# A change to a kernel

A Trainium2 kernel in Tile. Each change is traced through the code before it is run; then its result is given, and at the end why.

## The inputs

From the reference program:

~~~python
D_MODEL = 1024
BATCH = 1
SEQ = 512
DEPTH = 1
HG_HEADS = 4
HG_HEAD_K = 128
HG_HEAD_V = 128
HG_KEY = HG_HEADS * HG_HEAD_K
HG_VAL = HG_HEADS * HG_HEAD_V
GLA_HEADS = 4
GLA_HEAD_K = 64
GLA_HEAD_V = 128
GLA_KEY = GLA_HEADS * GLA_HEAD_K
GLA_VAL = GLA_HEADS * GLA_HEAD_V
GLA_GATE_RANK = 16
GLA_GATE_NORMALIZER = 16.0
MIX_WIDTH = HG_VAL + GLA_VAL
IN_SPLITS = (HG_KEY, HG_KEY, HG_VAL, HG_VAL, GLA_KEY, GLA_KEY, GLA_VAL, GLA_GATE_RANK, GLA_VAL)
IN_WIDTH = sum(IN_SPLITS)
CHUNK = 64
PEER_HEADS = 8
PEER_N_KEYS = 128
PEER_N_EXPERTS = PEER_N_KEYS * PEER_N_KEYS
PEER_QUERY_DIM = 256
PEER_HALF = PEER_QUERY_DIM // 2
PEER_TOPK = 16
PEER_BLOCK = 128
EPS = 1e-6
D_MIX = D_MODEL
HEAD_DIM = 64
RET_WIDTH = D_MIX // 2
SB_WIDTH = D_MIX - RET_WIDTH
N_RET_HEADS = RET_WIDTH // HEAD_DIM
N_SB_HEADS = SB_WIDTH // HEAD_DIM
RET_CHUNK = 128
SB_BLOCK = 128
ROPE_BASE = 10000.0
IN_COLS = 4 * RET_WIDTH + 3 * SB_WIDTH
N_KEYS = 128
N_EXPERTS = N_KEYS * N_KEYS
def setup_inputs(seed=0):
    out = dict(first_inputs(seed))
    for name, value in second_inputs(seed + 1).items():
        if name != "x":
            out[name + "_2"] = value
    return out
def setup_inputs(seed=0):
    import zlib
    import numpy as np
    out = dict(_drawn_inputs(seed))
    spreads = {}
    factors = {'hg_lower_logits': 3.486,
     'hg_norm_g': 2.736,
     'sb_q_gain_2': 2.977,
     'sb_k_gain_2': 3.081,
     'gla_norm_g': 3.164,
     'norm2_g': 2.691}
    for name, (base, spread) in spreads.items():
        noise = np.random.default_rng([zlib.crc32(name.encode()), seed]).standard_normal(out[name].shape)
        drawn = base * np.exp(spread * noise) if base else spread * noise
        out[name] = __import__('jax').numpy.asarray(drawn.astype(out[name].dtype))
    for name, factor in factors.items():
        out[name] = (out[name] * factor).astype(out[name].dtype)
    return out
~~~

## The kernel

This version passes the check below. Parts that the changes do not touch are left out, as marked.

~~~python
from contextlib import ExitStack
from itertools import zip_longest
import numpy as np
import concourse.bacc as bacc
import concourse.bass as bass
import concourse.tile as tile
from concourse import mybir
from concourse.bass_utils import run_bass_kernel_spmd
F32 = mybir.dt.float32
F32R = mybir.dt.float32r
F16 = mybir.dt.float16
I32 = mybir.dt.int32
U32 = mybir.dt.uint32
AF = mybir.ActivationFunctionType
ALU = mybir.AluOpType
AX = mybir.AxisListType
PSUM = bass.MemoryType.PSUM
DRAM = bass.MemoryType.DRAM
T = 512
NT = 4
D = 1024
NK = 8
EPS = 1e-6
NE = 128
SPANS = (64, 32, 16, 8, 4, 2, 1)
STAIR = ((0, 1, 16), (1, 1, 8), (2, 1, 5), (3, 1, 4), (4, 1, 3), (5, 3, 2), (8, 8, 1))
NCAND = sum(n * m for _, n, m in STAIR)
GRP = 2
NEARLY = 28
NHELD = 0
FRONT = 4
MLAG = 1
QY = 1
NG = 3
P3A = 1
UV = 1
LQ2 = 20
YK = 2
EB = 4
DEF = 0
UNT = 3
LP2 = 4
HGP = (0, 1, 2)
ADA = (8, 7, 7)
ADA0 = 0
SHB = (0,)
HALVES = ((0, 512), (512, 1024))
S1 = 2
YR = 2
YS = 2
YH = 1
LP0 = 4
OB = 5
SLAB = 32
RAW = 4
XB = 8
MP1 = 1
MP2 = 2
SY = 0
SZ = 1
GB = 3
GATE = 2.0 ** 15
# ... lines 63 to 66 left out
SB = 1
SPE = 0
SHP = 3
RP_ACT = (0, 1)
PICK_MM = (45, 30, 30) + 8 * (27,) + (54,)
QUAD_MM = 13
LAST_MM = 8
PK = 2
LAG = 3
DOT = 2
POOL_L = 1
POOL_EQ = 9
PQ0 = 0
GEND = 6
VD = 2
TD = T - 128
class K:
    def __init__(self, ctx, tc, a):
        self.tc, self.nc, self.a = tc, tc.nc, a
        nc = self.nc
        self.const = ctx.enter_context(tc.tile_pool(name="const", bufs=1))
        self.strm = ctx.enter_context(tc.tile_pool(name="strm", bufs=2))
        self.ps = ctx.enter_context(tc.tile_pool(name="ps", bufs=2, space=PSUM))
        self.dram = ctx.enter_context(tc.tile_pool(name="dram", bufs=1, space=DRAM))
        c = self.const
        self.ident = c.tile([128, 128], F32, name="ident")
        nc.scalar.dma_start(self.ident, a["c_ident"])
        self.iota = c.tile([128, 128], F32, name="iota")
        nc.gpsimd.iota(self.iota, pattern=[[1, 128]], base=0, channel_multiplier=0,
                       allow_small_or_imprecise_dtypes=True)
        self.mhalf = c.tile([128, 1], F32, name="mhalf")
        nc.vector.memset(self.mhalf, -0.5)
        self.XH = c.tile([128, NK, T], F32R, name="XH")
        self.XL = c.tile([128, NK, T], F32R, name="XL")
    def mm_tile(self, name, shape=(128, 512), tag="mm"):
        return self.ps.tile(list(shape), F32, name=name, tag=tag, bufs=4 if tag == "mm" else 2)
    def mm3(self, out, lH, lL, rH, rL, start, stop):
        mm = self.nc.tensor.matmul
        mm(out, lH, rH, start=start, stop=False)
        mm(out, lH, rL, start=False, stop=False)
        mm(out, lL, rH, start=False, stop=stop)
    def split(self, H, L, src, engine=None):
        self.nc.scalar.activation(H, src, AF.Copy)
        return (engine or self.nc.vector).tensor_tensor(L, src, H.bitcast(F32), op=ALU.subtract)
    def ln_exp(self):
        self.nc.scalar.preload_act_table_set("natural_log_exp_and_others")
    def rstd(self, pool, y, n, name, eps=EPS):
        nc, g = self.nc, y.shape[1]
        sq = pool.tile([128, g, n], F32, name=name + "q", tag="rsq", bufs=1)
        nc.scalar.activation(sq, y, AF.Square)
        r = pool.tile([128, g], F32, name=name, tag=f"rs{g}", bufs=4)
# ... lines 118 to 120 left out
        else:
            e = eps if len(eps.shape) == 2 else r.rearrange("p (c h) -> p c h", c=eps.shape[1])
            nc.vector.scalar_tensor_tensor(e, e, 1.0 / n, eps, op0=ALU.mult, op1=ALU.add)
        nc.gpsimd.tensor_tensor(r, r, self.mhalf.to_broadcast([128, g]), op=ALU.pow)
        return r[:, :, None].to_broadcast([128, g, n])
    def turned(self, src, tag="mm", n=NT):
        p = self.mm_tile("tu", tag=tag)
        for c in range(n):
            self.nc.tensor.transpose(p[:, c * 128:(c + 1) * 128], src(c), self.ident)
        return p
    def square_mean(self, out, junk, src):
        self.nc.scalar.activation(junk, src, AF.Square, scale=1.0 / 32, accum_out=out)
    def turn(self, xn, t):
        nc, c = self.nc, slice(t * 128, (t + 1) * 128)
        for half in range(2):
            p = self.mm_tile("xt", tag="u")
            for b in range(4):
                k = 4 * half + b
                nc.tensor.transpose(p[:, b * 128:(b + 1) * 128], xn[:, k * 128:(k + 1) * 128], self.ident)
            p = p.rearrange("p (k t) -> p k t", k=4)
            H, L = (x[:, 4 * half:4 * half + 4, c] for x in (self.XH, self.XL))
            nc.scalar.activation(H, p, AF.Copy)
            nc.vector.tensor_tensor(L, p, H.bitcast(F32), op=ALU.subtract)
    def half_mean(self, pool, t, half):
        rs = pool.tile([128, 1], F32, name=f"rh{t}", tag="rrh", bufs=NT)
        j = pool.tile([128, D], F32, name="rsj", tag="rsj", bufs=1)
        self.square_mean(rs, j[:, :512], half)
        return rs
    def rms_rows(self, pool, t, row, gain, out=None, shift=None, known=None):
        nc = self.nc
        rs = pool.tile([128, 1], F32, name=f"rs{t}", tag="rrs", bufs=NT)
        j = pool.tile([128, D], F32, name="rsj", tag="rsj", bufs=1)
# ... lines 153 to 160 left out
        if out is None:
            out = pool.tile([128, D], F32, name=f"xn{t}", tag="xn", bufs=NT)
# ... lines 163 to 170 left out
class Steps:
    def __init__(self, gens=()):
        self.waiting, self.live, self.ready = list(gens), [], 0
    def add(self, gen):
        self.waiting.append(gen)
    def step(self):
        if self.waiting:
            self.live.append(self.waiting.pop(0))
        going = [g for g in self.live[::-1] if next(g, g) is not g][::-1]
        self.ready += len(self.live) - len(going)
        self.live = going
    def until(self, n=NT):
        while self.ready < n:
            self.step()
class Stream:
    def __init__(self, K_, srcs, on_pool=lambda n: False, own=None, count=0, bufs=0, start=RAW):
        self.K_, self.srcs, self.on_pool, self.own, self.count, self.own_bufs = K_, srcs, on_pool, own, count, bufs
        self.raw, self.part, self.at, self.cut, self.until = {}, {}, 0, 0, 0
        while self.at < min(start, len(srcs)):
            self.load()
    def load(self):
        n = self.at
        if n < len(self.srcs):
            self.raw[n] = self.K_.strm.tile([128, 1024], F32, name="sr", tag="raw", bufs=RAW)
            self.K_.nc.sync.dma_start(self.raw[n], self.srcs[n])
            self.at += 1
    def ready(self, n):
        K_, nc = self.K_, self.K_.nc
        while self.cut <= min(n, len(self.srcs) - 1):
            raw = self.raw.pop(self.cut)
            if self.cut < self.count:
                H, L = (self.own.tile([128, 1024], F32R, name=f"u{i}", tag="aw", bufs=self.own_bufs) for i in "HL")
            elif self.cut < self.until and self.cut % 3 == 2:
                H, L = (self.more.tile([128, 1024], F32R, name=f"u{i}", tag=f"m{i}", bufs=1) for i in "HL")
            else:
                H, L = (K_.strm.tile([128, 1024], F32R, name=f"u{i}", tag=f"s{i}", bufs=2) for i in "HL")
            nc.scalar.activation(H, raw, AF.Copy)
            (nc.gpsimd if self.on_pool(self.cut) else nc.vector).tensor_tensor(L, raw, H.bitcast(F32), op=ALU.subtract)
            self.part[self.cut] = H, L
            self.cut += 1
            self.load()
    def take(self, n, ahead=True):
        self.ready(n + ahead + (ahead and n + 2 < self.until))
        return self.part.pop(n)
class Filler:
    def __init__(self):
        self.items, self.at, self.gen = [], 0, None
    def add(self, gen, gate=lambda: True):
        self.items.append((gen, gate))
    def step(self):
        while self.at < len(self.items) and self.items[self.at][1]():
            if next(self.items[self.at][0], self) is not self:
                return True
            self.at += 1
        return False
    def run(self, count):
        for _ in range(count):
            if not self.step():
                return
    def need(self, item):
        while self.at <= item and self.step():
            pass
    def wait(self, item):
        self.need(item)
        while self.at <= item:
            yield
            self.need(item)
def weave(chains, filler, per, lag):
    live = []
    while chains or live:
        if chains and (not live or len(live) == 1 and live[0][1] >= lag):
            live.append([chains.pop(0), 0])
        for c in list(live):
            if next(c[0], c) is c:
                live.remove(c)
            c[1] += 1
            filler.run(per)
def columns(K_, ws, n, done):
    H, L = ws.take(n)
    p = K_.mm_tile("pc", tag="u")
    for k in range(NK):
        s = slice(k * 128, (k + 1) * 128)
        for i, (w, x) in enumerate(((H, K_.XH), (H, K_.XL), (L, K_.XH))):
            K_.nc.tensor.matmul(p, w[:, s], x[:, k, :], start=k == 0 and i == 0, stop=k == NK - 1 and i == 2)
            yield
    done(p)
def token_rows(K_, ws, n, XH, XL, tags, done, between=iter(()), steps=None, tail=False, order=range(NK)):
    outs = [K_.mm_tile(f"tr{t}", tag=tags[t]) for t in range(NT)]
    def part(u, t, w):
        for j in range(2):
            n, k = 2 * u + j, order[2 * u + j]
            s, c = slice(t * 128, (t + 1) * 128), slice(j * 512, (j + 1) * 512)
            K_.mm3(outs[t], XH[:, k, s], XL[:, k, s], w[0][:, c], w[1][:, c], n == 0, n == NK - 1)
        if u == 3:
            done(t, outs[t])
# ... lines 266 to 281 left out
    def __init__(self, K_, ws, n, XH, XL, order=range(NK)):
        self.K_, self.ws, self.n, self.XH, self.XL, self.order = K_, ws, n, XH, XL, order
    def parts(self, us):
        if 0 in us:
            self.outs = [self.K_.mm_tile(f"tr{t}") for t in range(NT)]
        for u in us:
            w = self.ws.take(self.n + u)
            for t in range(NT):
                s = slice(t * 128, (t + 1) * 128)
                for j in range(2):
                    c, k = slice(j * 512, (j + 1) * 512), self.order[2 * u + j]
                    self.K_.mm3(self.outs[t], self.XH[:, k, s], self.XL[:, k, s], w[0][:, c], w[1][:, c],
                                u + j == 0, 2 * u + j == NK - 1)
                    yield
def gated_linear(K_, pool, q, k, lg, heads, vt, masks, ones, done, qz=None, through=None):
    nc = K_.nc
    nh = len(heads)
    cum = pool.tile([128, T], F32, name="cum", tag="cum", bufs=2)
# ... lines 300 to 305 left out
    X = {}
    def prep(li):
        s = levels[li]
        nb = T // (2 * s)
        by = lambda x: x.rearrange("p (b t) -> p b t", t=2 * s)
        X[li] = pool.tile([128, T], F32, name="X", tag="X", bufs=XB)
# ... lines 312 to 319 left out
        Z[li] = pool.tile([128, nh, T // 2], F32, name="Z", tag="X", bufs=XB)
# ... lines 321 to 323 left out
    Z = {}
# ... lines 325 to 337 left out
    ke = pool.tile([128, 3, 128], F32, name="ke", tag="ke", bufs=2)
# ... lines 339 to 341 left out
    qe = pool.tile([128, T], F32, name="qe", tag="qe", bufs=2)
    el = pool.tile([128, NT], F32, name="el", tag="el", bufs=2)
    v0, vn = heads[0][2] * 128, nh * 128
    S = []
    PT = [pool.tile([128, NT, 128], F32, name=f"PT{i}", tag=f"PT{i}", bufs=2) for i in range(nh)]
    for li, s in enumerate(levels):
# ... lines 348 to 380 left out
        if li == 1:
            keT = pool.tile([128, 3, 128], F32, name="keT", tag="keT", bufs=2)
# ... lines 383 to 389 left out
        if li in (3, 4, 5):
# ... lines 391 to 393 left out
            S.append(pool.tile([128, vn], F32, name=f"S{c}", tag=f"S{c}", bufs=2))
# ... lines 395 to 415 left out
def mixer1(K_, keep_, pool, vh, MH, ML, ws, out):
    nc, a = K_.nc, K_.a
    def load(name, shape, src, dt=F32):
        t = keep_.tile(shape, dt, name=name)
        nc.scalar.dma_start(t, src)
        return t
# ... lines 422 to 427 left out
    ones = keep_.tile([128, 128], F32, name="ones")
    nc.gpsimd.memset(ones, 1.0)
    wlh = keep_.tile([128, NK * 16], F32R, name="wlh")
    wll = keep_.tile([128, NK * 16], F32R, name="wll")
    K_.split(wlh, wll, wlow)
    lm = pool.tile([128, 4], F32, name="lm")
    nc.vector.tensor_tensor(lm, lgt[:, 0], lgt[:, 1], op=ALU.max)
    le = pool.tile([128, 2, 4], F32, name="le")
    nc.vector.tensor_tensor(le, lgt, lm[:, None, :].to_broadcast([128, 2, 4]), op=ALU.subtract)
    nc.scalar.activation(le, le, AF.Exp)
    ls = pool.tile([128, 4], F32, name="ls")
    nc.vector.tensor_tensor(ls, le[:, 0], le[:, 1], op=ALU.add)
    lb = pool.tile([128, 4], F32, name="lb")
    nc.vector.reciprocal(lb, ls)
    nc.vector.tensor_tensor(lb, lb, le[:, 0], op=ALU.mult)
    om = pool.tile([128, 4], F32, name="om")
    nc.vector.tensor_scalar(om, lb, -0.5, 0.5, op0=ALU.mult, op1=ALU.add)
    nc.vector.tensor_tensor(lb, lb, om, op=ALU.add)
    hn = pool.tile([128, 2], F32, name="hn")
    nc.vector.tensor_scalar(hn, hng, 0.5, None, op0=ALU.mult)
    vg = [pool.tile([128, 512], F32, name=f"vg{t}") for t in range(NT)]
    tl = lambda name, bufs=2: pool.tile([128, T], F32, name=name, tag=name, bufs=bufs)
    def v_done(dst):
        def f(t, p):
            nc.scalar.activation(dst[t], p, AF.Copy)
        return f
    low = tl("g")[:16]
    def low_rank():
        p = K_.mm_tile("plow", tag="u")
        for k in range(NK):
            K_.mm3(p[:16, :], wlh[:, k * 16:(k + 1) * 16], wll[:, k * 16:(k + 1) * 16],
                   K_.XH[:, k, :], K_.XL[:, k, :], k == 0, k == NK - 1)
        nc.scalar.activation(low, p[:16, :], AF.Copy)
    key2 = [pool.tile([128, 2, T], F32, name=f"key{i}", tag=f"key{i}") for i in range(2)]
    keys = [key2[hd // 2][:, hd % 2] for hd in range(4)]
    logs = [pool.tile([128, T], F32, name=f"log{hd}") for hd in range(6)]
    def forget(hd):
        def f(p):
            nc.scalar.activation(keys[hd], p, AF.Tanh, scale=0.5)
            nc.vector.tensor_scalar(keys[hd], keys[hd], om[:, hd:hd + 1], lb[:, hd:hd + 1], op0=ALU.mult, op1=ALU.add)
        return f
# ... lines 469 to 489 left out
    F = Filler()
    raw, gate = {}, {}
    def keep(key, scale=1.0):
        def f(p):
            raw[key] = tl(key[0])
            nc.scalar.activation(raw[key], p, AF.Copy, scale=scale)
        return f
    def silu2(store, key, tag, bufs):
        def f(p):
            store[key] = tl(tag, bufs)
            nc.scalar.activation(store[key], p, AF.Tanh, scale=0.5)
            nc.vector.scalar_tensor_tensor(store[key], store[key], 1.0, p, op0=ALU.add, op1=ALU.mult)
        return f
# ... lines 503 to 527 left out
    def hgrn(hd):
        F.need(2 * hd)
        yield from gated_linear(K_, pool, raw.pop(("hq", hd)), keys[hd], logs[hd], [(0, 128, hd)], vh, masks, ones,
                                finish(hd, 2 * hd + 1, 4 * EPS))
    def gla(pr):
        F.need(9 + 4 * pr)
        yield from gated_linear(K_, pool, raw.pop(("hq", 4 + pr)), raw.pop(("hf", 4 + pr)), logs[4 + pr],
                                [(0, 64, 2 * pr), (64, 64, 2 * pr + 1)], vg, masks, ones, finish(4 + 2 * pr, 10 + 4 * pr),
                                pool.tile([128, 2, T], F32, name="qz", tag=f"key{pr}"), lambda: through.append(pr))
# ... lines 537 to 540 left out
def first_order():
    o = [4, 5, 6, 7]
    for hd in range(4):
        o += [hd, 8 + hd]
    for pr in range(2):
        o += [12 + pr, 14 + pr, 16 + 2 * pr, 17 + 2 * pr]
    return o
MAGIC = 12582912.0
TWO_PI = (6.28125, float(np.float32(2 * np.pi - 6.28125)),
# ... lines 550 to 564 left out
def top_k(K_, pool, ws, first, subk, TV, TI, side):
    nc = K_.nc
    def scores(hp, qT):
# ... lines 568 to 571 left out
        S = [sc[:, t * 128:(t + 1) * 128] for t in range(NT)]
        V, X = ([y[t][:, hp // 2, hp % 2, :] for t in range(NT)] for y in (TV, TI))
        rest = [pool.tile([128, 128], F32, name="rest", tag="rest", bufs=NT) for _ in range(NT)]
        for lo in (0, 8):
# ... lines 576 to 579 left out
            if lo == 0:
                for t in range(NT):
                    nc.vector.match_replace(rest[t], V[t][:, 0:8], S[t], -3.0e38)
                S = rest
    last = None
    for hp in range(16):
        if hp < len(first):
            p = first[hp]
        else:
            H, L = ws.take(hp)
# ... lines 590 to 593 left out
        qT = pool.tile([128, T], F32, name="qT", tag="qT", bufs=2)
# ... lines 595 to 602 left out
def carved(tile):
    at = [0]
    def part(shape, name, dt=F32):
        n = int(np.prod(shape[1:]))
        p = tile[:, at[0]:at[0] + n]
        at[0] += n
        if dt != F32:
            p = p.bitcast(dt)
        axes = "abc"[:len(shape) - 1]
        return p.rearrange(f"p ({' '.join(axes)}) -> p {' '.join(axes)}", **dict(zip(axes, shape[1:])))
    return part
def pick(K_, pool, TV, TI, out, keep=None, space=None):
    nc = K_.nc
    t = space or (lambda shape, n, dt=F32: pool.tile(shape, dt, name=n, tag="pk_" + n, bufs=1))
    TF = TI.bitcast(F32)
# ... lines 618 to 630 left out
    for h0 in (0, 4):
        heads = range(h0, h0 + 4)
        rest = [t([128, NCAND], f"rest{h % 4}") for h in heads]
        C = [cand[:, h] for h in heads]
        for lo in (0, 8):
            B, P = ([y[:, h, lo:lo + 8] for h in heads] for y in (best, pos))
# ... lines 637 to 640 left out
            if lo == 0:
                for i in range(4):
                    nc.vector.match_replace(rest[i], B[i], C[i], -3.0e38)
                C = rest
# ... lines 645 to 648 left out
    g3 = g.rearrange("p (h k) -> p h k", h=8)
    nc.vector.tensor_tensor(g3, best, best[:, :, 0:1].to_broadcast([128, 8, 16]), op=ALU.subtract)
    waiting = []
    def reduced():
        q, eq = waiting.pop(0)
        nc.vector.tensor_reduce(posf[:, q * 16:(q + 1) * 16], eq, axis=AX.X, op=ALU.add)
    for q in range(8):
        s = slice(q * 16, (q + 1) * 16)
        eq = pool.tile([128, 16, NCAND], F32, name="eq", tag="eq", bufs=EB)
        nc.vector.tensor_tensor(eq, posf[:, s][:, :, None].to_broadcast([128, 16, NCAND]),
                                K_.iota[:, None, :NCAND].to_broadcast([128, 16, NCAND]), op=ALU.is_equal)
        (nc.gpsimd if q % POOL_EQ == PQ0 else nc.vector).tensor_tensor(eq, eq, code[:, q:q + 1, :].to_broadcast([128, 16, NCAND]), op=ALU.mult)
        while len(waiting) > max(DEF, 0):
            reduced()
        waiting.append((q, eq))
        if DEF < 0:
            reduced()
        if q == 3:
            nc.scalar.activation(g, g, AF.Exp)
        if q % QY == QY - 1:
            yield
    while waiting:
        reduced()
    sm = t([128, 8], "sm")
    nc.vector.tensor_reduce(sm, g3, axis=AX.X, op=ALU.add)
    nc.vector.reciprocal(sm, sm)
    nc.vector.tensor_tensor(g3, g3, sm[:, :, None].to_broadcast([128, 8, 16]), op=ALU.mult)
    if keep is not None:
        nc.vector.tensor_copy(keep[0], posf)
# ... lines 678 to 686 left out
    for i, x in enumerate((i1, i2, g)):
        nc.tensor.transpose(pt[:, i * 128:(i + 1) * 128], x, K_.ident)
    idx = pool.tile([128, 4, 128], F16, name="idx", tag="idx", bufs=2)
    nc.scalar.activation(idx[:, 0:2], pt[:, :256].rearrange("p (i t) -> p i t", i=2), AF.Copy)
    nc.scalar.activation(idx[:, 2], pt[:, 256:384], AF.Copy, scale=GATE)
    nc.vector.scalar_tensor_tensor(idx[:, 3], pt[:, 256:384], GATE, idx[:, 2], op0=ALU.mult, op1=ALU.subtract)
    out.append(idx)
class Gathered:
    def __init__(self, K_, pool, rows, hn, U, V):
        self.K_, self.rows, self.hn, self.U, self.V = K_, rows, hn, U, V
        t = lambda n, c, dt=F32: pool.tile([128, c], dt, name=n)
        self.ids, self.g, self.a = t("gid", 128, I32), t("gg", 128), t("ga", 128)
        self.n, self.queue = 0, []
    def fetch(self, upto):
        while self.n < min(256, upto):
            v, s = divmod(self.n, 128)
            r = self.rows.tile([128, D], F32, name="gr", tag="gr", bufs=5)
            self.K_.nc.gpsimd.indirect_dma_start(out=r, out_offset=None, in_=self.V if v else self.U,
                                                 in_offset=bass.IndirectOffsetOnAxis(ap=self.ids[:, s:s + 1], axis=0))
            self.queue.append((v, s, r))
            self.n += 1
    def use(self, upto):
        nc = self.K_.nc
        while self.queue and self.n - len(self.queue) < upto:
            v, s, r = self.queue.pop(0)
            w = self.a[:, s:s + 1]
            if not v:
                nc.vector.scalar_tensor_tensor(r, r, 1.0, self.hn, op0=ALU.mult, op1=ALU.mult, accum_out=w)
                continue
            if s == 0:
                nc.scalar.activation(self.a, self.a, AF.Gelu)
                nc.vector.tensor_tensor(self.a, self.a, self.g, op=ALU.mult)
                nc.scalar.activation(self.acc, r, AF.Copy, scale=w)
            elif s == 1:
                nc.vector.tensor_scalar(self.acc2, r, w, None, op0=ALU.mult)
            elif s % VD == 1:
                nc.vector.scalar_tensor_tensor(self.acc2, r, w, self.acc2, op0=ALU.mult, op1=ALU.add)
            else:
                nc.scalar.activation(r, r, AF.Copy, scale=w)
                nc.gpsimd.tensor_tensor(self.acc, self.acc, r, op=ALU.add)
class Inward:
    def __init__(self, K_, ws, first, order, tile, done):
        self.K_, self.ws, self.first, self.order, self.tile, self.done = K_, ws, first, order, tile, done
        self.mm = 0
    def run(self, count):
        K_, nc = self.K_, self.K_.nc
        for _ in range(count):
            n, i = divmod(self.mm, 24)
            if n >= len(self.order):
                return
            if i == 0:
                self.part = self.ws.take(self.first + n)
                self.p = K_.mm_tile("pu", tag="u")
            k, j = divmod(i, 3)
            w = self.part[j // 2][:, k * 128:(k + 1) * 128]
            x = (K_.XL if j == 1 else K_.XH)[:, k, 128:]
            nc.tensor.matmul(self.p[:, :TD], w, x, start=i == 0, stop=i == 23)
            self.mm += 1
            if i == 23:
                e = self.order[n]
                A = self.tile(e)
                nc.scalar.activation(A, self.p[:, :TD], AF.Gelu)
                self.done(e, A)
def spread(count, n):
    return [p for p in range(n) if (p * count) // n != ((p - 1) * count) // n]
def when():
    n = NE // GRP
    early = [p + FRONT for p in spread(NEARLY, n - FRONT)]
    return early, [p for p in range(n) if p not in early]
def in_order():
    return [g * GRP + j for part in when() for g in part for j in range(GRP)]
class Ahead:
    def __init__(self, K_, wq, sub, U, bufs):
        pool = lambda name: K_.tc.tile_pool(name=name, bufs=1, reuse_waits="tile", side="right")
        self.best, self.query = ExitStack(), ExitStack()
        tv = self.best.enter_context(pool("tv"))
        self.TV = [tv.tile([128, 8, 2, 16], F32, name=f"TV{t}") for t in range(NT)]
        self.TI = [tv.tile([128, 8, 2, 16], U32, name=f"TI{t}") for t in range(NT)]
        self.qp = self.query.enter_context(pool("qy"))
        self.subk = self.qp.tile([128, 16, 128], F32, name="subk")
        self.ws = Stream(K_, [wq[hp] for hp in range(16)] + [U[e] for e in in_order()],
                         lambda i: i >= LP0 and i < 16 + GRP * NEARLY and i % POOL_L == 0, self.qp, 2, bufs)
        K_.nc.sync.dma_start(self.subk, sub)
        self.ws.ready(1)
def peer(K_, ctx, hn, ah, first, V, UN, VN, side, end):
    nc, tc = K_.nc, K_.tc
    slabs = TD // SLAB
    gd = K_.dram.tile([slabs, 128, NE, SLAB], F32, name="gd", tag="gd", bufs=2)
    ad = K_.dram.tile([NE, 128, TD], F32, name="ad", tag="ad", bufs=2)
    inner = ExitStack()
    gp = ctx.enter_context(tc.tile_pool(name="gt", bufs=1, reuse_waits="tile"))
    pool = inner.enter_context(tc.tile_pool(name="pe", bufs=1, reuse_waits="tile"))
    n = NE // GRP
    early, late = when()
    held = [early[i] for i in spread(NHELD, NEARLY)]
    A = {}
    def a_tile(e):
        if e // GRP in held:
            return pool.tile([128, TD], F32, name=f"A{e}", tag=f"A{e}", bufs=1)
        return pool.tile([128, TD], F32, name="A", tag="A", bufs=GRP * (FRONT + 2))
    def done(e, t):
        p = e // GRP
        if p in early and p not in held:
            nc.sync.dma_start(ad[e], t)
        else:
            A[e] = t
    inw = Inward(K_, ah.ws, 16, in_order(), a_tile, done)
    gat = Gathered(K_, gp, pool, hn, UN, VN)
    TV, TI = ah.TV, ah.TI
    with ah.best as c1:
        with ah.query:
            for _ in top_k(K_, ah.qp, ah.ws, first, ah.subk, TV, TI, side):
                inw.run(24)
        tk = c1.enter_context(tc.tile_pool(name="tk", bufs=1, reuse_waits="tile", side="right"))
        ah.ws.more, ah.ws.until = tk, 16 + GRP * NEARLY - UNT
        found = []
        iota4 = tk.tile([128, 128, 4], F16, name="iota4")
        nc.gpsimd.tensor_copy(iota4, K_.iota[:, :, None].to_broadcast([128, 128, 4]))
        staged = lambda: tk.tile([128, 128, SLAB], F32, name="st", tag="st", bufs=2)
        picks = [pick(K_, tk, TV[0], TI[0], None, (gat.ids, gat.g), carved(staged().rearrange("p i t -> p (i t)")))]
        picks += [pick(K_, tk, TV[t], TI[t], found) for t in range(1, NT)]
        for i, _ in enumerate(zip_longest(*picks[:2])):
            inw.run(PICK_MM[min(i, len(PICK_MM) - 1)])
        gat.fetch(2)
        for t in range(1, NT):
            idx, waiting = found[t - 1], []
            ahead = picks[t + 1] if t + 1 < NT else iter(())
            for q in range(32 + LAG):
                if q < 32:
                    o1 = tk.tile([128, 128, 4], F16, name="o1", tag="o1", bufs=2)
                    o2 = tk.tile([128, 128, 4], F16, name="o2", tag="o2", bufs=OB)
                    og = tk.tile([128, 2, 128, 4], F16, name="og", tag="og", bufs=OB)
                    x = slice(4 * q, 4 * q + 4)
                    for o, i in ((o1, 0), (o2, 1)):
                        nc.vector.tensor_tensor(o, iota4, idx[:, i, None, x].to_broadcast([128, 128, 4]),
                                                op=ALU.is_equal)
                    nc.vector.tensor_tensor(og, o1[:, None].to_broadcast([128, 2, 128, 4]),
                                            idx[:, 2:4, None, x].to_broadcast([128, 2, 128, 4]), op=ALU.mult)
                    waiting.append((og, o2))
# ... lines 826 to 830 left out
                    inw.run(QUAD_MM if t + 1 < NT else LAST_MM)
# ... lines 832 to 834 left out
                og, o2 = waiting.pop(0)
                p = K_.mm_tile("pg")
                for i in range(4):
                    for part in range(2):
                        nc.tensor.matmul(p[:, i * 128:(i + 1) * 128], o2[:, :, i], og[:, part, :, i],
                                         start=part == 0, stop=part == 1)
                y = 4 * r % SLAB
                if y == 0:
# ... lines 843 to 850 left out
        inw.run(GRP * NEARLY * 24 - inw.mm)
    pv = inner.enter_context(tc.tile_pool(name="pv", bufs=1, reuse_waits="tile", side="right"))
    gat.acc, gat.acc2 = (pv.tile([128, D], F32, name=x) for x in ("gacc", "gacc2"))
    acc = [K_.mm_tile(f"acc{i}", tag="mm" if i < 4 else "acc") for i in range(6)]
    G, W, vraw, vpart = {}, {}, {}, {}
    def load_g(q):
        if q < NE // 4:
            G[q] = pv.tile([128, slabs, 4, SLAB], F32, name="G", tag="G", bufs=2)
            nc.sync.dma_start(G[q].rearrange("p s a t -> p s (a t)"),
                              gd[:, :, 4 * q:4 * q + 4, :].rearrange("s p a t -> p s (a t)"))
    def load_a(p):
        if p in early and p not in held:
            for e in range(p * GRP, (p + 1) * GRP):
                A[e] = a_tile(e)
                nc.sync.dma_start(A[e], ad[e])
    def load_v(i):
        if i < 2 * n:
            vraw[i] = pv.tile([128, GRP, 512], F32, name="vr", tag="vr", bufs=4)
            nc.sync.dma_start(vraw[i], V[i // 2, i % 2])
    def split_v(i):
        if i < 2 * n:
            vpart[i] = [pv.tile([128, GRP, 512], F32R, name=x, tag=x, bufs=3) for x in ("VH", "VL")]
            K_.split(*vpart[i], vraw.pop(i))
            load_v(i + 4)
    def weigh(p, j):
        e = p * GRP + j
        if e < NE:
            w = pv.tile([128, TD], F32, name="W", tag="W", bufs=2)
            W[e] = [pv.tile([128, TD], F32R, name=x, tag=x, bufs=3 * GRP) for x in ("WH", "WL")]
            nc.vector.tensor_tensor(w.rearrange("p (s t) -> p s t", s=slabs),
                                    A.pop(e).rearrange("p (s t) -> p s t", s=slabs), G[e // 4][:, :, e % 4, :], op=ALU.mult)
            K_.split(*W[e], w)
    fresh = lambda p: p in late
    inw.run(24 * GRP)
    for i in range(4):
        load_v(i)
    load_g(0)
    inw.run(24 * GRP)
    load_g(1)
    split_v(0)
    inw.run(24 * GRP * (FRONT - 3))
    for j in range(GRP):
        weigh(0, j)
    inw.run(24 * GRP)
    weights = [4 if p + 2 >= FRONT and fresh(p + 2) else 1 for p in range(n - 1)]
    total, done_, base = sum(weights[:n - GEND]) * 6, 0, gat.n
    def tile(kind):
        if kind == "row":
            return pool.tile([128, D], F32, name="gr", tag="gr", bufs=5)
        return pv.tile([128, GRP, 512], F32, name="vr", tag="vr", bufs=4).rearrange("p j c -> p (j c)")
    for p in range(n - 1):
# ... lines 902 to 905 left out
        for b in range(6):
# ... lines 907 to 910 left out
            VH, VL = vpart[2 * p + half]
            for j in range(GRP):
                WH, WL = W[p * GRP + j]
# ... lines 914 to 917 left out
            if p + 2 >= FRONT and fresh(p + 2):
                inw.run(4 * GRP)
            if b in (1, 3):
                weigh(p + 1, b // 2)
# ... lines 922 to 933 left out
    for t in range(3):
        s = slice(t * 128, (t + 1) * 128)
        for half in range(2):
            VH, VL = vpart[2 * n - 2 + half]
            for j in range(GRP):
                WH, WL = W[(n - 1) * GRP + j]
                K_.mm3(acc[2 * t + half], WH[:, s], WL[:, s], VH[:, j], VL[:, j], False, j == GRP - 1)
        steps.add(end.rows(t + 1, acc[2 * t:2 * t + 2]))
        steps.step()
    end.close(steps)
    inner.close()
def ada_block(K_, b, raw, cs, mod):
    K_.nc.vector.scalar_tensor_tensor(raw, raw, 1.0, cs, op0=ALU.mult, op1=ALU.mult, accum_out=mod[:, b:b + 1])
def rotary_tables(K_, pool, cos, sin):
    nc, a = K_.nc, K_.a
    t = lambda n, tag, dt=F32: pool.tile([128, T], dt, name=n, tag=tag)
    pi, ang, n, rs, rc = t("rpi", "rpi", I32), *(t(x, x) for x in ("rang", "rn", "rs", "rc"))
    nc.scalar.dma_start(pi, a["positions"].to_broadcast([128, T]))
    fr = pool.tile([128, 1], F32, name="rfr")
    nc.scalar.dma_start(fr, a["c_freq"])
# ... lines 954 to 956 left out
    for r, off in ((rs, 0.0), (rc, 0.25)):
# ... lines 958 to 964 left out
        if off:
            nc.vector.tensor_scalar(r, r, float(np.float32(np.pi / 2)), None, op0=ALU.add)
        nc.vector.tensor_scalar(r, r, 3.1415925, -3.1415925, op0=ALU.min, op1=ALU.max)
        yield
    yield
    for dst, r in ((sin, rs), (cos, rc)):
        nc.scalar.activation(dst, r, AF.Sin)
OUT_ORDER = (0, 1, 4, 5, 2, 6, 3, 7)
def second_order():
    o = [8 + pr for pr in range(NG)]
    for pr in range(4):
        o += [pr, 4 + pr] + [8 + pr] * (pr >= NG)
    return o
SPAN = ((0, 0, 512), (1, 512, 384), (3, 896, 128), (2, 1024, 256))
BANKS = ((0, SPAN[:1]), (512, SPAN[1:3]), (1024, SPAN[3:]))
def mixer2(K_, stack, pool, rv, cos, sin, MH, ML, ws, out):
    nc, a, tc = K_.nc, K_.a, K_.tc
    def load(name, shape, src):
        t = pool.tile(shape, F32, name=name)
        nc.scalar.dma_start(t, src)
        return t
    tmp = pool
    def tl(name, cols=T, bufs=2):
        return tmp.tile([128, cols], F32, name=name, tag=name, bufs=bufs)
    weps = load("weps", [128, NT, 8], a["c_eps"])
    own = pool.tile([128, 128], F32, name="own")
# ... lines 991 to 994 left out
    neg = pool.tile([128, 128], F32, name="neg")
    nc.gpsimd.memset(neg, -1.0)
    triR, negR = (pool.tile([128, 128], F32R, name=n) for n in ("triR", "negR"))
# ... lines 998 to 1002 left out
    sv = [pool.tile([128, 512], F32, name=f"sv{t}") for t in range(NT)]
    def v_done(dst):
        def f(t, p):
            nc.scalar.activation(dst[t], p, AF.Copy)
        return f
    gates, raw, used = [], {}, set()
    def gate_done(p):
        gates.append(pool.tile([128, T], F32, name=f"gate{len(gates)}"))
        nc.scalar.activation(gates[-1], p, AF.Silu)
    xs = {key: [pool.tile([128, T], F32, name=f"{key}{pr}") for pr in range(4)] for key in ("sq", "sk")}
    rows = {}
    def norm_done(key):
        def mult(t, p, rs):
            rows[key, t] = tl("xr", bufs=8)
            by = lambda x: x.rearrange("p (h d) -> p h d", h=8)
            nc.vector.tensor_tensor(by(rows[key, t]), by(p), rs, op=ALU.mult)
        late = []
        def f(t, p):
            rs = K_.rstd(tmp, p.rearrange("p (h d) -> p h d", h=8), 64, "rsx")
            late.append((t, p, rs))
            if t:
                mult(*late.pop(0))
            if t == NT - 1:
                mult(*late.pop(0))
        return f
    def turn(key, col):
        for pr in range(4):
            p = K_.turned(lambda c: rows[key, c][:, pr * 128:(pr + 1) * 128])
            nc.vector.tensor_scalar(xs[key][pr], p, sg[:, col:col + 1], None, op0=ALU.mult)
    with tc.tile_pool(name="mx2a", bufs=1, reuse_waits="tile") as tmp:
# ... lines 1033 to 1048 left out
    tmp = stack.enter_context(tc.tile_pool(name="mx2b", bufs=1, reuse_waits="tile"))
    F = Filler()
    def keep(key, scale=1.0):
        def f(p):
            w, x = tl(key[0], bufs=1), tl(key[0] + "r", bufs=1)
            nc.scalar.activation(w, p, AF.Copy, scale=scale)
            for r in range(0, 128, 32):
                nc.sync.dma_start(x[r:r + 32], w[r ^ 32:(r ^ 32) + 32])
            raw[key] = w, x
        return f
    def taken(key, pr):
        return lambda: (key, pr - 1) in used or pr == 0
    def late_gate(p):
        g = tl("lg", bufs=1)
        nc.scalar.activation(g, p, AF.Exp, scale=-1.0)
        nc.scalar.activation(g, g, AF.Ln, bias=1.0)
        nc.scalar.activation(g, g, AF.Exp, scale=-1.0)
        gates.append(pool.tile([128, T], F32, name=f"gate{len(gates)}"))
        nc.vector.tensor_tensor(gates[-1], g, p, op=ALU.mult)
# ... lines 1068 to 1075 left out
    def weighted(y, i, v, hd, P):
        for I in range(NT):
            n = 0
            for S, at, _ in SPAN:
                if S <= I:
                    c = at + (I - S) * 128
                    nc.tensor.matmul(y[:, I, i], P[:, c:c + 128], v[S][:, hd * 64:(hd + 1) * 64], start=n == 0, stop=n == I)
                    n += 1
    def heads(p):
        return p.rearrange("p (c h d) -> p c h d", c=NT, h=2)
    def groups(p):
        return p.rearrange("p (g d) -> p g d", g=8)
    def strict(P, at):
        nc.gpsimd.affine_select(P[:, at:at + 128], P[:, at:at + 128], pattern=[[1, 128]], base=0,
                                channel_multiplier=-1, compare_op=ALU.is_gt, fill=0.0)
    def retention(pr, rest):
# ... lines 1092 to 1106 left out
        P = []
# ... lines 1108 to 1143 left out
    def normed(pr, y):
        m = pool.tile([128, 8], F32, name="rm", tag="rm", bufs=2)
# ... lines 1146 to 1160 left out
    def stick_head(hd, W):
# ... lines 1162 to 1166 left out
        parts = lambda name, n: [tmp.tile([128, n], F32R, name=name + x, tag=name + x, bufs=1) for x in "HL"]
        Y, U = {}, {}
# ... lines 1169 to 1233 left out
        H, L = MH[:, 4 + pr, :], ML[:, 4 + pr, :]
        nc.scalar.activation(H, p, AF.Copy, scale=sg[:, 2:3])
        nc.vector.scalar_tensor_tensor(L, p, sg[:, 2:3], H.bitcast(F32), op0=ALU.mult, op1=ALU.subtract)
    def stick():
        live, W = [], None
        for n in range(4 * 8 + 12):
            if n < 32 and n % 4 == 0:
                W = W if n % 8 else []
                live.append(stick_head(n // 4, W))
            live = [g for g in live if next(g, g) is not g]
            yield
    def ret():
        tail, rest = iter(()), []
        for pr in range(4):
            for _ in retention(pr, rest):
                next(tail, None)
                yield
            yield from tail
            tail = rest.pop()
        yield from tail
# ... lines 1254 to 1257 left out
def body(tc, a, out, stop=None):
    nc = tc.nc
    with ExitStack() as ctx:
        k = K(ctx, tc, a)
        c = k.const
        hd = k.dram.tile([NT, 128, D], F32, name="hd")
        x2 = k.dram.tile([NT, 128, D], F32, name="x2")
        x3 = k.dram.tile([NT, 128, D], F32, name="x3")
        grow = c.tile([128, NT, 8], F32, name="grow")
        modd = k.dram.tile([48, 128], F32, name="modd")
        mod = c.tile([128, 48], F32, name="mod")
        left = list(range(48))
        ms=ExitStack(); ms.enter_context(tc.manual_schedule())
        def pool_of(stack, name, **kw):
            return stack.enter_context(tc.tile_pool(name=name, bufs=1, reuse_waits="tile", **kw))
        def gain_row(pool, src, name):
            g = pool.tile([128, D], F32, name=name)
            nc.scalar.dma_start(g, src.to_broadcast([128, D]))
            return g
        def row(o, n):
            nc.sync.dma_start(o, modd[8 * n:8 * n + 8, :].rearrange("(x b) p -> x (b p)", x=1).to_broadcast([128, D]))
            return o
        def values(dst):
            def f(t, p):
                nc.scalar.activation(dst[t], p, AF.Copy)
            return f
        junk = lambda pool: pool.tile([128, D], F32, name="rsj", tag="rsj", bufs=1)
        def early_ada(pool):
            cs = pool.tile([128, D], F32, name="cs2")
            nc.sync.dma_start(cs, a["c"].to_broadcast([128, D]))
            th = pool.tile([128, D], F32, name="th", tag="rsj", bufs=1)
            raw = []
            def load(n):
                for _ in range(n):
                    b = left.pop(0)
                    raw.append((b, pool.tile([128, D], F32, name="ar", tag="ar", bufs=max(ADA))))
                    nc.sync.dma_start(raw[-1][1], a["ada_w"][b])
# ... lines 1295 to 1306 left out
        with ExitStack() as c1:
            mp = pool_of(c1, "mp1")
            MH = mp.tile([128, NK, T], F32R, name="MH")
            ML = mp.tile([128, NK, T], F32R, name="ML")
            vh = [mp.tile([128, 512], F32, name=f"vh{t}") for t in range(NT)]
            cm = ExitStack()
            mc = pool_of(cm, "mc")
            with ExitStack() as c0:
                pool = pool_of(c0, "nm1")
                xs = [pool.tile([128, D], F32, name=f"x{t}") for t in range(NT)]
# ... lines 1317 to 1335 left out
                token_rows(k, ws, 0, k.XH, k.XL, ["mm"] * 4, values(vh), early, Steps(norms))
# ... lines 1337 to 1339 left out
            with tc.tile_pool(name="mx1", bufs=1, reuse_waits="tile") as pool:
# ... lines 1341 to 1345 left out
            hn = ada.tile([128, D], F32, name="ghn")
# ... lines 1347 to 1349 left out
            ab = ada.tile([128, 48], F32, name="ab")
            nc.scalar.dma_start(ab, a["ada_b"])
            ng = ada.tile([128, 2, NK], F32, name="ng")
            nc.scalar.dma_start(ng, a["norm_gain_2"])
            pool = pool_of(c1, "po1")
            h = [pool.tile([128, D], F32, name=f"h{t}") for t in range(NT)]
# ... lines 1356 to 1359 left out
            def add(half):
                def f(t, p):
                    s = h[t][:, half * 512:(half + 1) * 512]
                    nc.vector.tensor_tensor(s, s, p, op=ALU.add)
                    if half:
                        steps.add(k.rms_rows(pool, t, h[t], g2, hn if t == 0 else None, None, k.half_mean(pool, t, h[t][:, :512])))
                        steps.step()
                return f
# ... lines 1368 to 1379 left out
        wide = lambda pool, bufs=2: pool.tile([128, D], F32, name="aw", tag="aw", bufs=bufs)
# ... lines 1381 to 1412 left out
        class Between:
            def start(self, tile):
                self.tile, self.h, self.out = tile, [], []
                for t in range(NT):
                    self.h.append(tile("row"))
                    nc.sync.dma_start(self.h[t], hd[t])
                self.ws = Stream(k, [a["w2_mv"][i] for i in range(16)] + [a["w2_ct"][i] for i in second_order()]
                                 + [a["w2_out"][i] for i in range(8)], lambda i: LP2 < i < LQ2 and i % MP2 == 0)
                self.junk = tile("row")
            def ahead(self):
                self.ws.ready(1)
            def rows(self, t, parts):
# ... lines 1425 to 1429 left out
                v = ada.tile([128, 2], F32, name="v", tag="v", bufs=NT)
                k.square_mean(v[:, 0:1], self.junk, h)
                hg = self.tile("wide")
# ... lines 1433 to 1447 left out
            def close(self, steps):
                self.first = []
                token_rows(k, self.ws, 0, k.XH, k.XL, ["mm"] * 4, lambda *p: self.first.append(p), steps=steps)
                for t, hg, v in self.out:
                    nc.scalar.activation(hg, hg, AF.Copy, scale=v[:, 0:1])
                    nc.sync.dma_start(x2[t], hg)
# ... lines 1454 to 1462 left out
        with ExitStack() as c1:
            mp = pool_of(c1, "mp2")
            MH = mp.tile([128, NK, T], F32R, name="MH")
            ML = mp.tile([128, NK, T], F32R, name="ML")
            cos, sin = mp.tile([128, T], F32, name="cos"), mp.tile([128, T], F32, name="sin")
            rv = [mp.tile([128, 512], F32, name=f"rv{t}") for t in range(NT)]
# ... lines 1469 to 1478 left out
            h = [pool.tile([128, D], F32, name=f"h{t}") for t in range(NT)]
            hn = pool_of(c2, "gt2", side="right").tile([128, D], F32, name="ghn")
            for t in range(NT):
                nc.sync.dma_start(h[t], x2[t])
            g1, shift, scale = (row(pool.tile([128, D], F32, name=f"row{i}"), i) for i in (2, 3, 4))
            steps = Steps()
            def add(half):
                def f(t, p):
                    c_ = slice(half * 512, (half + 1) * 512)
                    m = pool.tile([128, 512], F32, name="m", tag="m", bufs=2)
                    nc.vector.tensor_tensor(m, p, g1[:, c_], op=ALU.mult)
                    (nc.vector if half else nc.gpsimd).tensor_tensor(h[t][:, c_], h[t][:, c_], m, op=ALU.add)
                    if half:
                        steps.add(k.rms_rows(pool, t, h[t], scale, hn if t == 0 else None, shift, k.half_mean(pool, t, h[t][:, :512])))
                        steps.step()
                return f
# ... lines 1495 to 1504 left out
        class Last:
            def start(self, tile):
                self.tile, self.h = tile, []
                for t in range(NT):
                    self.h.append(tile("row"))
                    nc.sync.dma_start(self.h[t], x3[t])
                self.gate = row(tile("row"), 5)
            def ahead(self):
                pass
            def rows(self, t, parts):
                y, n = self.tile("wide"), D // len(parts)
                for i, p in enumerate(parts):
                    s = slice(i * n, (i + 1) * n)
                    nc.vector.tensor_tensor(y[:, s], p, self.gate[:, s], op=ALU.mult)
                yield
                for i in range(2):
                    s = slice(i * 512, (i + 1) * 512)
                    (nc.vector if t == NT - 1 or i else nc.gpsimd).tensor_tensor(y[:, s], y[:, s], self.h[t][:, s], op=ALU.add)
                    nc.sync.dma_start(out[t * 128:(t + 1) * 128, s], y[:, s])
            def close(self, steps):
                steps.until()
# ... lines 1526 to 1528 left out
def pack_ct(w):
    n = w.shape[1] // 128
    return np.ascontiguousarray(w.reshape(NK, 128, n, 128).transpose(2, 1, 0, 3)).reshape(n, 128, 1024)
def pack_mv(w):
    m = w.shape[1] // 512
    return np.ascontiguousarray(w.reshape(4, 2, 128, m, 512).transpose(3, 0, 2, 1, 4)).reshape(m * 4, 128, 1024)
def pack_keys(k):
    return np.ascontiguousarray(k.reshape(16, 128, 128).transpose(2, 0, 1))
def pack_u(u):
    return np.ascontiguousarray(u.reshape(NE, 128, NK, 128).transpose(0, 3, 2, 1)).reshape(NE, 128, 1024)
def pack_v(v):
    return np.ascontiguousarray(v.reshape(NE // GRP, GRP, 128, 2, 512).transpose(0, 3, 2, 1, 4))
def cols(v):
    return np.ascontiguousarray(v.reshape(-1, 128).T)
def level_masks():
    m = np.zeros((6, 128, 128), np.float32)
    i, j = np.arange(128)[None, :], np.arange(128)[:, None]
    m[0] = i == j
    for li, s in enumerate(SPANS[:1:-1], 1):
        m[li] = (i // (2 * s) == j // (2 * s)) & (i // s % 2 == 1) & (j // s % 2 == 0)
    return np.ascontiguousarray(m.transpose(1, 0, 2))
def retention_decay(power):
    lg = np.log1p(-(2.0 ** (-5.0 - np.arange(8))))
    i = np.arange(T).reshape(NT, 128).T
    return np.exp(power * lg * i[:, :, None])
def arrays_of(inp):
# ... lines 1555 to 1587 left out
    a["sb_gain"] = np.ascontiguousarray(np.tile(np.stack(
# ... lines 1589 to 1596 left out
    a["c_freq"] = np.tile(np.outer([-1, 1], 10000.0 ** (-np.arange(32) / 32)).astype(np.float32).ravel(), 2).reshape(128, 1)
# ... lines 1598 to 1600 left out
def kernel(**inputs):
    arrays = arrays_of(inputs)
    nc = bacc.Bacc("TRN2", target_bir_lowering=False, num_devices=1)
    a = {n: nc.dram_tensor(f"in_{n}_dram", v.shape, mybir.dt.from_np(v.dtype), kind="ExternalInput").ap()
         for n, v in arrays.items()}
    out = nc.dram_tensor("out_0_dram", (T, D), F32, kind="ExternalOutput").ap()
    with tile.TileContext(nc) as tc:
        body(tc, a, out)
    r = run_bass_kernel_spmd(nc, [{f"in_{n}_dram": v for n, v in arrays.items()}], core_ids=[0])
    return r.results[0]["out_0_dram"].reshape(1, T, D)
~~~

## The check

Each version is built for the chip and then run in the instruction-level simulator with its race detector on. The run must end, and the outputs must be finite and agree with the reference within bounds. A version can fail by a data race, a semaphore race, a deadlock, NaN or inf, wrong values, a read of memory that it has not written, or a refusal by the build. The simulator fills memory that was never written with NaN and refuses most reads of bytes that still belong to an earlier tile. Tile gives a tile its slot at its first write; tiles of one tag take their slots in the order in which the code first writes them, while other ready work may be reordered; a deadlock over slots is found when the kernel is built.

## Change 1, to the kernel above

~~~diff
--- before.py
+++ after.py
@@ -26,7 +26,7 @@
 STAIR = ((0, 1, 16), (1, 1, 8), (2, 1, 5), (3, 1, 4), (4, 1, 3), (5, 3, 2), (8, 8, 1))
 NCAND = sum(n * m for _, n, m in STAIR)
 GRP = 2
-NEARLY = 28
+NEARLY = 31
 NHELD = 0
 FRONT = 4
 MLAG = 1
@@ -69,13 +69,13 @@
 SHP = 3
 RP_ACT = (0, 1)
 PICK_MM = (45, 30, 30) + 8 * (27,) + (54,)
-QUAD_MM = 13
+QUAD_MM = 17
 LAST_MM = 8
 PK = 2
 LAG = 3
 DOT = 2
 POOL_L = 1
-POOL_EQ = 9
+POOL_EQ = 2
 PQ0 = 0
 GEND = 6
 VD = 2
@@ -813,16 +813,15 @@
             ahead = picks[t + 1] if t + 1 < NT else iter(())
             for q in range(32 + LAG):
                 if q < 32:
-                    o1 = tk.tile([128, 128, 4], F16, name="o1", tag="o1", bufs=2)
-                    o2 = tk.tile([128, 128, 4], F16, name="o2", tag="o2", bufs=OB)
+                    o = tk.tile([128, 2, 128, 4], F16, name="o", tag="o", bufs=OB)
                     og = tk.tile([128, 2, 128, 4], F16, name="og", tag="og", bufs=OB)
                     x = slice(4 * q, 4 * q + 4)
-                    for o, i in ((o1, 0), (o2, 1)):
-                        nc.vector.tensor_tensor(o, iota4, idx[:, i, None, x].to_broadcast([128, 128, 4]),
-                                                op=ALU.is_equal)
-                    nc.vector.tensor_tensor(og, o1[:, None].to_broadcast([128, 2, 128, 4]),
-                                            idx[:, 2:4, None, x].to_broadcast([128, 2, 128, 4]), op=ALU.mult)
-                    waiting.append((og, o2))
+                    spread_ = [128, 2, 128, 4]
+                    nc.vector.tensor_tensor(o, iota4[:, None].to_broadcast(spread_),
+                                            idx[:, 0:2, None, x].to_broadcast(spread_), op=ALU.is_equal)
+                    nc.vector.tensor_tensor(og, o[:, 0:1].to_broadcast(spread_),
+                                            idx[:, 2:4, None, x].to_broadcast(spread_), op=ALU.mult)
+                    waiting.append((og, o))
                     if q % DOT == DOT - 1:
                         gat.use(gat.n - 2)
                         gat.fetch(gat.n + 1)
@@ -832,11 +831,11 @@
                 if q < LAG:
                     continue
                 r = q - LAG
-                og, o2 = waiting.pop(0)
+                og, o = waiting.pop(0)
                 p = K_.mm_tile("pg")
                 for i in range(4):
                     for part in range(2):
-                        nc.tensor.matmul(p[:, i * 128:(i + 1) * 128], o2[:, :, i], og[:, part, :, i],
+                        nc.tensor.matmul(p[:, i * 128:(i + 1) * 128], o[:, 1, :, i], og[:, part, :, i],
                                          start=part == 0, stop=part == 1)
                 y = 4 * r % SLAB
                 if y == 0:
~~~

### Trace

1. Hunks in order.
   - `NEARLY` 28 to 31: the sets of `when()`, `in_order()`, the stream bound `16 + GRP * NEARLY`, and which A tiles go through `ad`.
   - `QUAD_MM` 13 to 17: matmuls of `inw` per quad for t = 1, 2. `POOL_EQ` 9 to 2: the engine of the multiply in `pick`.
   - o1 (2 slots) and o2 (5 slots) become one `o` [128, 2, 128, 4] F16 with 5 slots in `tk`; two compares become one.
   - The pop and the matmul's stationary operand read `o[:, 1, :, i]`.

2. `o`: the compare writes `o[:, 0]` from `idx[:, 0]` and `o[:, 1]` from `idx[:, 1]`, as o1 and o2 had. `iota4[:, None]` is [128, 1, 128, 4], and `idx[:, 0:2, None, x]` is [128, 2, 1, 4]; both broadcast to [128, 2, 128, 4]. The product reads `o[:, 0:1]`, written one instruction earlier, and Tile orders that pair. All operands are F16 in SBUF from partition 0. Equivalent values.

3. Slots of `o`: does LAG = 3 fit 5 slots? At q = 0, 1, 2 three are pending. At q = 3 a fourth is written, then `waiting.pop(0)` hands the first to the matmuls. At q = 31 the same holds, and q = 32 to 34 drain. At most 4 are live. `o2` had the same 5 slots, so the depth is enough.

4. Matmul: `o[:, 1, :, i]` is [128, 128] with step 4, the layout of `o2[:, :, i]`. `start=part == 0, stop=part == 1` on one 128-column range is unchanged, so each group still closes before the next opens in the bank.

5. Space: old 2 x 1024 + 5 x 1024 = 7168 B per partition; new 5 x 2048 = 10240 B. Growth is 3072 B in `tk`. The total cannot be formed from the printed lines.

6. `POOL_EQ = 2`: q = 0, 2, 4, 6 multiply on GpSimd, where only q = 0 did. Operands are `eq` and `code`, with no PSUM tile among the printed ones. `while len(waiting) > max(DEF, 0)` reduces the previous q before appending, so 4 slots of `eq` suffice. The Trainium skill's account of the port shared by VectorE and GpSimd makes this a matter of time, not values.

7. Sets: `spread(31, 60)` takes 0, 2, ..., 30, 31, 33, ..., 59. Early is 4, 6, ..., 34, 35, 37, ..., 63 (31 groups). Late is 0 to 3, 5, 7, ..., 33, 36, ..., 62 (33 groups). After the four front groups, each late group p + 2 gets 6 x 8 = 48 matmuls in the loop, the last at p = 60. Group 63 now comes from `ad`; `done` stores it and `load_a(63)` would read it. Its call in the loop is left out. No index leaves range.

8. Does `inw` stay within the early part while `tk` is open? `inw.run(GRP * NEARLY * 24 - inw.mm)` only tops up; `Inward.run` has no stop at 1488. The quad run sits under `if q < 32`, so 32 times per t. Old: 2 x 32 x 13 + 32 x 8 = 1088. New: 2 x 32 x 17 + 256 = 1344. The growth is 256, while the early part grows by 6 x 24 = 144. Any overrun therefore grows by 112 matmuls, 4.67 experts.

9. Size of the overrun: `pick` is partly left out, but its printed q loop yields 8 times with QY = 1. Those alone give 45 + 30 + 30 + 5 x 27 = 240. So new `inw.mm` is at least 1584 against 1488, at least 96 over: 4 late experts, without counting `top_k`. The shape of `PICK_MM` (3 entries, 8 of 27, then 54) points to 12 trips, 375 matmuls. Then the total is 1719, 231 over, which is 9 whole late experts. Old under the same count: 1463 against 1344, 119 over, 4 whole experts. `top_k` adds 24 for each yield.

10. Do the A slots carry that? Tag "A" has `GRP * (FRONT + 2)` = 12 slots. Early tiles leave by DMA to `ad`. A late tile is kept by `A[e] = t` until `weigh` pops it. After the `tk` block come `24 * GRP`, `24 * GRP` and `24 * GRP * (FRONT - 3)`, six more experts, and only then `weigh(0, j)`.
   - Old with 12 trips: (119 + 144) / 24 = 10 whole experts, within 12. Two `top_k` yields would make 12, still within.
   - New with 12 trips: (231 + 144) / 24 = 15 whole experts before the first `weigh`.
   - New with only 8 trips: (96 + 144) / 24 = 10, which fits.
   - New with 11 trips: 321, so 177 over, and (177 + 144) / 24 = 13; one too many already.

11. Could the excess tile simply wait for `weigh`? The Gelu that writes it is ahead of the copies of `K_.split(*W[e], w)` on ScalarE, and the Trainium skill calls that queue strict FIFO. The multiply of `weigh(0, 0)` on VectorE may free A[0] for the 13th tile. The 14th needs the multiply of `weigh(0, 1)`. That stands behind the subtraction of `weigh(0, 0)`, which needs the H copy on ScalarE, which stands behind the 14th tile's Gelu. With 14 or more tiles the ring closes. The body also runs under `tc.manual_schedule()`, so no reordering is evident that would lift `weigh` forward.

12. Stream during the overrun: `until` is 16 + 62 - 3 = 75. Cuts past it use the tags sH and sL, so nothing in `tk` is read after it closes. No fault there.

13. Weighing: the one-hot merge, the masks and the GpSimd share keep the values. The riskiest place is the pace of `inw`: 256 more matmuls against 144 more early work, with 12 A slots and the first release after six further experts. The trip count of `pick` and the yields of `top_k` are partly unseen, so this is not certain; 12 trips are the count that the constants suggest. The forecast is a cycle over the A slots found at build, with a pass next if the hidden yields are few.

Verdict before the run: it deadlocks (chance of passing: 42 in 100).

### Result

The version deadlocked.

~~~text
DeadlockException: Deadlock detected!
Tile gr_8895 (needed by I-8898, InstDMACopy from kernel.py::704) is waiting for a slot of tag 'gr' (without tag= or offset=, a tile's tag is its name) of pool 'pe' (bufs=5); all of that tag's slots are held by gr_8267, gr_8326, gr_8384, gr_8801, gr_8844.
Tile A_8538 (needed by I-8539, InstActivation from kernel.py::748) is waiting for a slot of tag 'A' (without tag= or offset=, a tile's tag is its name) of pool 'pe' (bufs=12); all of that tag's slots are held by A_7597, A_7678, A_7763, A_7848, A_7933, A_8013, A_8103, A_8183, A_8272, A_8353, A_8462, A_8495.
Tile sr_8544 (needed by I-8545, InstDMACopy from kernel.py::195) is waiting for a slot of tag 'raw' of pool 'strm' (bufs=4); all of that tag's slots are held by sr_8278, sr_8359, sr_8468, sr_8501.
If the tiles on a line above must be live at the same time, raise bufs= for their tag or give some of them another tag.
  line 1606, in kernel: with tile.TileContext(nc) as tc:
~~~

## Trying a fix

Steps 8 to 11 found this. The message shows twelve slots of tag 'A' held, A_7597 to A_8495, while A_8538 waits on its activation. The waits of gr_8895 and sr_8544 are likely consequences. A repair can bound unweighed late experts; a cap keeps QUAD_MM at 17.

~~~diff
--- before.py
+++ after.py
@@ -828,5 +828,5 @@
                     if q % PK == 0:
                         next(ahead, None)
-                    inw.run(QUAD_MM if t + 1 < NT else LAST_MM)
+                    inw.run(min(QUAD_MM if t + 1 < NT else LAST_MM, 24 * GRP * (NEARLY + 2) - inw.mm))
                 if q < LAG:
                     continue
~~~

The quad loop now stops at 1584 matmuls, four experts past the early 62. Six more before the first weigh make ten live A tiles, within 12; after both front weighs and two more experts it is again ten. A negative count runs nothing, and every expert is still produced before use. The left-out place of load_a and the start of the next Stream could still tighten slots, but a two-group lead is likely close to the passing kernel's. Chance of passing: 83 in 100.

The patched version passed the check.

The run confirms that the cap removes the deadlock with the other hunks kept: the two versions differ in that line alone. It does not show the count of ten live tiles or the left-out place of `load_a`, and the patched version was not run on a chip. The patch cures the fault and keeps every line of the change. It gives up late matmuls in the last quads, which now run after the `tk` block. A lower `QUAD_MM` or `LAST_MM` was another place.

## Why change 1 failed

The ring closes earlier than step 11 has it. `inw.run(24 * GRP)` runs twice before `split_v(0)`, and the second run holds the thirteenth tile's Gelu. The H copy of `split_v(0)` stands behind that Gelu on ScalarE. The matching subtraction stands on VectorE before the multiply of `weigh(0, 0)`, which alone could release the first A tile. The stream closes the same ring: the `take` that starts the next expert puts an H copy on ScalarE behind that Gelu, and for these late parts its subtraction is on VectorE, also before the multiply of `weigh(0, 0)`. So up to twelve tiles before the first `weigh` fit. A thirteenth fits only if its Gelu comes after `split_v(0)` and no further expert has been started before `weigh(0, 0)`.

The rule comes from the code's slot count and order under `tc.manual_schedule()`, with the Trainium skill's strict FIFO for ScalarE and VectorE.

The first kernel was protected by a smaller overrun. With the likely 12 trips and one `top_k` yield it is 143 matmuls over, and (143 + 144) / 24 gives 11 whole experts before `weigh`. The changed version is 255 over by that count, which gives 16.

On a chip. The build stops while the instructions are being ordered, so no program exists and nothing reaches a chip.

The trace in hindsight. The forecast of a deadlock was right. Steps 8 to 10 decided it: the pace of `inw` against 12 A slots. Step 11 is false for this version where it says that the multiply of `weigh(0, 0)` "may free A[0] for the 13th tile": that multiply itself waits behind the thirteenth tile's Gelu. That the ring closes with 14 or more tiles holds, but here it closes at the thirteenth.

The 12 trips in step 9 were a guess over left-out lines of `pick`. Step 10's 15 tiles also leave out the yields of `top_k`; one such yield makes 16. The result settles the doubt in step 13 that the hidden yields might be few enough for a pass.

To carry over. When a change raises the pace of filler work that writes long-held tiles, count the tiles written before the first release against the tag's `bufs`, and look for every earlier instruction on the releasing engine that needs the blocked engine.
